# A change to a kernel

A Trainium2 kernel in raw Bass. Each change is traced through the code before it is run; then its result is given, and at the end why.

## The inputs

From the reference program:

~~~python
D_MODEL = 1024
BATCH = 1
SEQ = 128
DEPTH = 2
DEC_BATCH = 1
DEC_SEQ = 512
PAST_LEN = 128
GRID_W = 64
HEAD_DIM = 64
N_GROUPS = 4
GROUP_WIDTH = D_MODEL // N_GROUPS
N_HEADS = GROUP_WIDTH // HEAD_DIM
D_FF = ((8 * D_MODEL // 3 + 255) // 256) * 256
N_MOD = 9
GLA_RANK = 16
GLA_TAU = 16.0
CHUNK = 64
Q_BLOCK = 128
NA_KH = 8
NA_KW = 16
NA_QC = 16
NA_KCB = NA_QC + NA_KW
ROPE_BASE = 10000.0
EPS = 1e-6
SPLIT_SIZES = (GROUP_WIDTH,) * 4 + (2 * GLA_RANK,) + (GROUP_WIDTH,) * 3 + (GROUP_WIDTH,) * 4 + (2 * N_HEADS, 2 * N_HEADS) + (GROUP_WIDTH,) * 4
N_IN = sum(SPLIT_SIZES)
SPLIT_POINTS = tuple(int(s) for s in np.cumsum(SPLIT_SIZES)[:-1])
kernel_name = 'hybrid_diffusion_step'
~~~

The reference program's inputs, by name, type and shape:

~~~text
x_prompt: float32 [1, 128, 1024]
x_sample: float32 [1, 512, 1024]
cache_na_k: float32 [1, 2, 4, 128, 64]
cache_na_v: float32 [1, 2, 4, 128, 64]
state_gla: float32 [1, 2, 2, 4, 64, 64]
state_mlstm_C: float32 [1, 2, 2, 4, 64, 64]
state_mlstm_n: float32 [1, 2, 2, 4, 64]
state_mlstm_m: float32 [1, 2, 2, 4]
state_ret: float32 [1, 2, 2, 4, 64, 64]
c: float32 [1, 1024]
c_ctx: float32 [1024]
w_mod: float32 [2, 1024, 9216]
b_mod: float32 [2, 9216]
norm_w: float32 [2, 6, 1024]
ffn_w1: float32 [2, 2, 1024, 2816]
ffn_w3: float32 [2, 2, 1024, 2816]
ffn_w2: float32 [2, 2, 2816, 1024]
w_in: float32 [2, 1024, 3888]
w_out: float32 [2, 1024, 1024]
gla_w_a2: float32 [2, 2, 16, 256]
gla_b_a: float32 [2, 2, 256]
gla_norm_w: float32 [2, 64]
na_rpb: float32 [2, 4, 15, 31]
mlstm_b_i: float32 [2, 2, 4]
mlstm_b_f: float32 [2, 2, 4]
ret_decay: float32 [2, 2, 4]
ret_norm_w: float32 [2, 64]
~~~

## The kernel

This version passes the check below. Parts that the changes do not touch are left out, as marked.

~~~python
import concourse.bass as bass
from concourse import mybir
from contextlib import ExitStack
FP = mybir.dt.float32
FR = mybir.dt.float32r
ALU = mybir.AluOpType
ACT = mybir.ActivationFunctionType
AXX = mybir.AxisListType.X
P = 128
DM = 1024
KT = DM // P
SEQ, DEC = 128, 512
NTOK = SEQ + DEC
NT = NTOK // P
HALF = NTOK // 2
DEPTH = 2
FF = 2816
FT = FF // P
HD = 64
NH = 4
GW = NH * HD
EPS = 1e-6
BANK = 512
GF_T = FT // 2
SLOTS = 2
SLOT_W = 2 * DM
QSCALE = HD ** -0.5
TAU = 16.0
NEG = -1e30
ROWS, GRID_W, WIN = DEC // 64, 64, 16
SW = 2 * (HD + 1)
MOD_U = 3 * KT // 2
# ... lines 33 to 37 left out
U_D = U_A + 4
U_B = U_D + 4
# ... lines 40 to 62 left out
def build(nc, I, O):
    ctx = ExitStack()
    with ctx:
        def sb(name, words):
            return ctx.enter_context(nc.sbuf_tensor(name, [P, words], FP))
# ... lines 68 to 80 left out
        rstd = sb("rstd", NTOK)
        small = sb("small", 256)
        def split_sb(name, words):
            return ctx.enter_context(nc.sbuf_tensor(name, [P, 2, words], FR))
        h2 = split_sb("h2", KT * NTOK)[:, :, :].rearrange("p s (k n) -> p s k n", k=KT)
        w_split = [split_sb(f"wsplit{i}", SLOT_W) for i in range(SLOTS)]
        ARENA_W = 20736
        arena_at = -(-nc.sbuf_base // 32) * 32
        arena = sb("arena", ARENA_W)
        a2 = nc.alloc_sbuf_tensor_at("hidden", [P, 2, GF_T * NTOK], FR, offset=arena_at)[:, :, :]\
            .rearrange("p s (k n) -> p s k n", k=GF_T)
        ps = ctx.enter_context(nc.psum_tensor("ps", [P, 8 * BANK], FP))
# ... lines 93 to 95 left out
        def W(name, parts=P):
            a, w = PARAMS[name]
            return par[0:parts, a:a + w]
        def area(a, w):
            return arena[:, a:a + w]
        def tiles(ap, n):
            return ap.rearrange("p (t n) -> p t n", t=n)
        sqb = area(2 * GF_T * NTOK, NTOK)
        mrow = area(2 * GF_T * NTOK + NTOK, 256)
        yT = tiles(area(ARENA_W - KT * NTOK, KT * NTOK), KT)
        OT = tiles(area(0, 1280), NT)
        FM = tiles(area(1280, 2560), 4)
        TM0 = 3840
        T0 = TM0 + 5140
# ... lines 110 to 125 left out
        kTok = area(TM0 + 2580, 1280)
        ktC = area(TM0 + 3860, 1280)
        Wk = area(T0 + 3624, 1280)
        Bk = area(TM0 + 2560, 1280)
        QM = tiles(area(TM0, 1280), 2)
        KM = tiles(area(T0 + 4904, 1280), 2)
        wa2 = area(TM0 + 3840, 4 * P)
        Va = area(ARENA_W - 2560, 1280)
        Ga = area(TM0 + 1280, 1280)
        RQK = tiles(area(ARENA_W - 5120, 2560), NT)
        rot1 = tiles(area(TM0, 2560), NT)
        rot2 = tiles(area(T0, 2560), NT)
        Vd = area(TM0 + 2560, 1280)
        Gd = area(TM0 + 3840, 1280)
        ktD = area(T0 + 5160, 1280)
# ... lines 141 to 147 stand in the diff
        ident, ones = C("ident"), C("ones")
        causal = C("causal").rearrange("p (z i) -> p z i", z=2)
        anti = C("anti").rearrange("p (z i) -> p z i", z=2)
# ... lines 151 to 163 left out
        acc_add = sem("acc_add")
# ... lines 165 to 171 left out
        na_out = sem("na_out")
        m_out = sem("m_out")
        unit_done = sem("unit_done")
        unit_evac = sem("unit_evac")
        par_loaded = sem("par_loaded")
        mod_ready = sem("mod_ready")
        sq_ready = sem("sq_ready")
# ... lines 179 to 229 left out
        UD = lambda n: n + 1 + SLOTS
        EV = lambda n: n + 1 + 2
# ... lines 232 to 234 left out
        half = lambda n: (n % 2) * 4 * BANK
        G_C, G_A, G_D = 0, 1, 2
        CAT_TURNS = range(5, 11)
        R = lambda g, z, t: (g * 2 + z) * NT + t + 1
# ... lines 239 to 260 left out
        with nc.Fori(0, DEPTH) as l:
            with nc.Block() as block:
                @block.sync
                def _(sp):
                    sp.dma_start(par[:, :], I["par"][l]).then_inc(par_loaded, 16)
                    def load(n, words, src, i=0, du=2, ds=2):
                        if n - SLOTS in SPLIT:
                            sp.wait_ge(split_done, i * ds + SD(n - SLOTS))
                        else:
                            sp.wait_ge(unit_done, i * du + UD(n - SLOTS))
                        sp.dma_start(slot_ap(n, words), src).then_inc(loaded[slot(n)], 16)
# ... lines 272 to 306 left out
                def _(pool):
                    def split(n, words, i=0, du=2):
                        pool.wait_ge(loaded[slot(n)], i * (8 * du) + use(n))
                        k = SPLIT.index(n)
                        if k >= SLOTS:
                            pool.wait_ge(unit_done, i * du + UD(SPLIT[k - SLOTS]))
                        pool.sem_inc(split_begun, 1)
                        w, src = split_ap(n, words), slot_ap(n, words)
                        nc.gpsimd.tensor_scalar(w[:, 0], src, 1.0, 1.0, ALU.mult, ALU.mult).then_inc(pool_hi, 1)
# ... lines 316 to 339 left out
                def _(pe):
                    mm = pe.matmul
                    pe.sem_inc(unit_done, SLOTS)
                    def claim(n, i=0, du=2):
                        pe.wait_ge(split_done, i * 2 + SD(n))
                        pe.wait_ge(unit_evac, i * du + (n + 1))
                        return half(n)
                    def three_pass(out, w, x, first, last):
                        mm(out, w[0], x[0], start=first, stop=False)
                        mm(out, w[0], x[1], start=False, stop=False)
                        return mm(out, w[1], x[0], start=False, stop=last)
                    def mod(n, i=0, du=2):
                        pe.wait_ge(loaded[slot(n)], i * (8 * du) + use(n))
                        pe.wait_ge(unit_evac, i * du + (n + 1))
                        w = tiles(slot_ap(n, SLOT_W), KT)
                        for k in range(KT):
                            last = mm(ps[0:2, half(n):half(n) + 256], cond[:, k, :], w[:, k, :],
                                      start=k == 0, stop=k == KT - 1)
                        last.then_inc(unit_done, 1)
                    def mod_turn(n, q, i=0):
                        pe.wait_ge(mrow_ready, i + (q + 1))
                        pe.sem_inc(turn_begun, 1)
                        for m in range(2):
                            c = half(n) + BANK + 2 * m
                            last = pe.transpose(ps[:, c:c + 2], mrow[0:2, m * P:(m + 1) * P], ident[0:2, 0:2])
# ... lines 365 to 378 stand in the diff
                        last.then_inc(ss_done, 1)
                        if fill:
                            fill()
                        pe.wait_ge(rstd_ready, v + 1)
                    def feature_major(base, w, x, cols=P, between=None, need=None):
                        nk = w.shape[2]
                        for a in range(2):
                            for k in range(nk):
                                if need and a == 0:
                                    need(k)
                                last = three_pass(ps[0:cols, base + a * BANK:base + a * BANK + HALF],
                                                  (w[:, 0, k, :], w[:, 1, k, :]),
                                                  [x[:, p, k, a * HALF:(a + 1) * HALF] for p in range(2)],
# ... lines 392 to 395 left out
                    def first_products(s, base, blocks):
# ... lines 397 to 404 left out
                        last.then_inc(unit_done, 1)
# ... lines 406 to 408 left out
                    def up(n, i=0, du=2, between=None):
# ... lines 410 to 414 left out
                        feature_major(base + 2 * BANK, value, h2).then_inc(unit_done, 1)
                    def down(n, i=0, between=None, need=None):
                        base = claim(n, i)
                        w = split_ap(n, GF_T * P).rearrange("p s (f c) -> p s f c", f=GF_T)
                        feature_major(base, w, a2, between=between, need=need).then_inc(unit_done, 1)
# ... lines 420 to 456 left out
                    def features(n, need=None):
# ... lines 458 to 461 left out
                        last.then_inc(unit_done, 1)
                    def tokens(n):
# ... lines 464 to 470 left out
                        last.then_inc(unit_done, 1)
# ... lines 472 to 477 left out
                    def scan_group(g, z, k2, q2, qi, kt, v, vw):
# ... lines 479 to 486 left out
                        def scores(t):
# ... lines 488 to 496 left out
                            for f, a in HEADS:
                                rows = slice(a * HD, (a + 1) * HD)
# ... lines 499 to 553 left out
                    pe.wait_ge(unit_evac, EV(U_C + 3))
# ... lines 555 to 558 left out
                    pe.wait_ge(unit_evac, EV(U_A))
# ... lines 560 to 582 left out
                    pe.wait_ge(unit_evac, EV(U_A + 3))
                    pe.wait_ge(wa2_loaded, 16)
                    for z in range(2):
# ... lines 586 to 594 left out
                        pe.wait_ge(unit_evac, EV(U_D + z))
# ... lines 596 to 606 left out
                    pe.wait_ge(unit_evac, EV(U_D + 3))
# ... lines 608 to 615 left out
                    for z in range(2):
# ... lines 617 to 619 left out
                        scan_group(G_D, z, FM[:, 2:4, :], FM[:, 0:2, :], QD, tiles(ktD, NT), tiles(Vd, NT), HD)
                    pe.wait_ge(ot_done, R(G_D, 1, NT - 1))
                    features(U_B)
# ... lines 623 to 630 stand in the diff
                        t, h = b // NH, b % NH
                        f, a = HEADS[h]
                        if b >= 2:
# ... lines 634 to 645 stand in the diff
                        if b:
                            pe.wait_ge(na_ptc, b)
                        for j in range(1 if b < NH else NT):
                            last = tr(4 * BANK + j * P, SB[b % 2][:, j * P:(j + 1) * P])
                        last.then_inc(na_pt, 1)
                    def na_values(b):
# ... lines 652 to 656 left out
                        o = (6 + b % 2) * BANK
                        for j in range(n):
                            v = vb[:, 0, :] if t == 0 else vb[:, 1 + j, :] if j < NT - 1 else vc
# ... lines 660 to 667 stand in the diff
                            na_scores(b + 2)
                        na_values(b)
                    pe.wait_ge(na_oc, NT * NH)
# ... lines 671 to 681 left out
                def _(act):
# ... lines 683 to 686 left out
                    def norm(v, n0, per):
                        for k in range(KT):
                            if v % 2 == 0:
                                if v:
                                    act.wait_ge(x_ready, KT * (v // 2 - 1) + k + 1)
                                last = fn(yT[:, k, :], xT[:, k, :], ACT.Square)
# ... lines 693 to 699 stand in the diff
                                act.drain()
                                if k == 0:
                                    act.wait_ge(mod_ready, v // 2 + 1)
                                for c, cols in enumerate((slice(0, SEQ), slice(SEQ, NTOK))):
                                    last = fn(yT[:, k, cols], yT[:, k, cols], ACT.Copy,
                                              scale=gg_all[:, v // 2, k, c:c + 1])
# ... lines 706 to 708 left out
                        fn(halves(rstd[:, :]), acc(2 * BANK), ACT.Ln, scale=1.0 / DM, bias=eps)
                        act.drain()
                        fn(rstd[:, :], rstd[:, :], ACT.Exp, scale=-0.5).then_inc(rstd_ready, 1)
                    def modulate(s):
                        for k in range(KT):
                            act.wait_ge(hmul_ready, KT * s + k + 1)
                            for c, cols in enumerate((slice(0, SEQ), slice(SEQ, NTOK))):
                                last = fn(h2[:, 0, k, cols], yT[:, k, cols], ACT.Identity,
                                          bias=modS[:, 3 * KT * s + k, c:c + 1])
                            last.then_inc(h_hi, 1)
                    def ffn(s, j):
                        def one(n, i2, f, count, per):
                            act.wait_ge(a_lo, i2 * per + (count + 1))
                            act.wait_ge(unit_done, i2 * 2 + UD(n))
                            fn(halves(rstd[:, :]), acc(half(n)), ACT.Silu).then_inc(silu_done, 1)
                            act.wait_ge(unit_evac, i2 * 2 + EV(n))
                            fn(f, rstd[:, :], ACT.Copy).then_inc(a_hi, 1)
                        act.preload_act_table_set("silu_and_others")
                        if s:
                            act.wait_ge(na_out, 32)
                            act.wait_ge(st_out, 6 * 16)
                            act.wait_ge(m_out, 16)
                        for grp in range(2):
                            n = U_FFN[s] + grp * GRP_U[s]
                            c = j * FT + grp * GF_T
                            hi = a2[:, 0].rearrange("p k n -> p (k n)")
                            if s == 0:
                                with act.Fori(0, GF_T) as i:
                                    one(n + 1, i, hi[:, bass.ds(i * NTOK, NTOK)], c, 1)
                            else:
                                with act.Fori(0, GF_T // 2) as i:
                                    for u in range(2):
                                        one(n + u, i, hi[:, bass.ds(i * (2 * NTOK) + u * NTOK, NTOK)], c + u, 2)
                                one(n + GF_T - 1, 0, a2[:, 0, GF_T - 1, :], c + GF_T - 1, 0)
                    def three(dst, base):
                        for a in (0, 512, 1024):
                            w = min(512, 1280 - a)
                            last = fn(dst[:, a:a + w], ps[:, base + a:base + a + w], ACT.Copy)
                        return last
                    def softplus(buf, n):
                        act.drain()
                        fn(buf, buf, ACT.Exp, scale=-1.0)
                        act.drain()
                        return fn(buf, buf, ACT.Ln, bias=1.0)
                    def head_rstd(c):
# ... lines 754 to 756 left out
                        act.drain()
                        fn(small[:, 64:84], small[:, 64:84], ACT.Exp, scale=-0.5).then_inc(nrm_out, 1)
# ... lines 759 to 765 left out
                    def evac(n, dst, scale=1.0):
                        act.wait_ge(unit_done, UD(n))
                        act.wait_ge(unit_evac, EV(n - 1))
                        fn(dst, tiles(ps[:, half(n):half(n) + NT * GW], NT), ACT.Copy, scale=scale)\
                            .then_inc(unit_evac, 1)
                    def state_in(g, z):
# ... lines 772 to 774 left out
                        src = I["st_c"][l, z] if g == G_C else I["st_ad"][l, 0 if g == G_A else 1, z]
                        act.dma_start(Sin[:, order(z)[0], :, 0:w], src).then_inc(init_loaded, 16)
                    def state_out(g, z):
                        w = SW if g == G_C else P
                        act.wait_ge(t_done, R(g, z, 0))
                        act.dma_start((O["mc"], O["gla"], O["ret"])[g][l, z], Tst[:, 0, :, 0:w]).then_inc(st_out, 16)
# ... lines 781 to 795 left out
                    act.dma_start(O["mm"][l], small[0:64, 0:1]).then_inc(m_out, 16)
# ... lines 797 to 799 left out
                    fn(GM[0:64, :], GM[0:64, :], ACT.Exp, scale=-1.0).then_inc(gate_exp, 1)
# ... lines 801 to 804 left out
                    fn(small[:, 24:44], ps[:, 7 * BANK:7 * BANK + 20], ACT.Copy).then_inc(gate_cols, 1)
# ... lines 806 to 813 left out
                    act.wait_ge(unit_evac, EV(U_C + 3))
# ... lines 815 to 818 left out
                    for z in range(2):
# ... lines 820 to 828 left out
                        fn(small[:, 96:126], small[:, 96:126], ACT.Exp, scale=1.0 / TAU).then_inc(ae_ready, 1)
# ... lines 830 to 834 left out
                    act.wait_ge(unit_evac, EV(U_A + 3))
# ... lines 836 to 847 left out
                    for z in range(2):
                        for h, (f, a) in enumerate(HEADS):
                            fn(Dm[:, z, a, f, :], diff[:, z, :], ACT.Exp, scale=lg[:, 4 * z + h:4 * z + h + 1])
                        for f in range(2):
                            fn(qdec[:, z, f, :], prow[:, z, :], ACT.Exp, scale=lg[:, 8 + 2 * z + f:9 + 2 * z + f])
                    fn(small[:, 160:168], small[:, 160:168], ACT.Exp)
                    fn(small[:, 168:172], lg[:, 8:12], ACT.Exp, scale=float(P)).then_inc(dec_ready, 1)
                    for t in range(NT):
                        act.wait_ge(rt_done, t + 1)
                        b = (t % 2) * BANK
                        fn(FM[:, :, t * P:(t + 1) * P], tiles(ps[:, b:b + BANK], 4), ACT.Copy).then_inc(rt_evac, 1)
                    for z in range(2):
                        state_in(G_D, z)
                        state_out(G_D, z)
                    act.wait_ge(unit_evac, EV(U_D + 3))
                    head_rstd(2)
                    fn(Gd, Gd, ACT.Silu).then_inc(act_gate, 1)
# ... lines 865 to 871 stand in the diff
                        n = P if b < NH else NTOK
                        act.wait_ge(na_max, b + 1)
                        fn(SB[b % 2][:, 0:n], SB[b % 2][:, 0:n], ACT.Exp, bias=small[:, 176 + b:177 + b],
                           accum_out=small[:, 200 + b:201 + b]).then_inc(na_e, 1)
                    def turned(b):
                        n = P if b < NH else NTOK
# ... lines 878 to 880 left out
                        for a in range(0, n, BANK):
                            w = min(BANK, n - a)
                            last = fn(PT[:, a:a + w], ps[:, 4 * BANK + a:4 * BANK + a + w], ACT.Copy)
# ... lines 884 to 889 left out
                            probs(b + 2)
                        if b in CAT_TURNS:
                            cat_upper(b - CAT_TURNS[0])
                    concat(4, 4 * BANK)
                    cat_upper(6)
                    cat_upper(7)
                    norm(3, U_OUT, 2)
                    norm(4, 0, 1)
                    modulate(2)
                    ffn(2, 1)
                    norm(5, U_ALL - KT, 1)
                @block.vector
                def _(dve):
                    V = nc.vector
                    dve.sem_inc(unit_evac, 2)
# ... lines 905 to 909 left out
                    bmod = W("bmod")
                    normw = tiles(W("normw"), 6)
                    def mod_rows(n, i2):
                        dve.wait_ge(unit_done, i2 * 2 + UD(n))
                        V.tensor_copy(mrow[0:2, :], ps[0:2, half(n):half(n) + 256]).then_inc(mrow_ready, 1)
                    def mod_cols(n, q, i1=0):
                        dve.wait_ge(mtr_done, i1 + (q + 1))
                        m = i1 * 2 + 2 * q
                        V.tensor_tensor(modS[:, bass.ds(m, 2), :], tiles(ps[:, half(n) + BANK:half(n) + BANK + 4], 2),
                                        par[:, bass.ds(m + PARAMS["bmod"][0], 2)]
                                        .unsqueeze(2).to_broadcast([P, 2, 2]), ALU.add).then_inc(unit_evac, 1)
                    def mod_scales(s):
                        m0 = 3 * KT * s
                        g = lambda i: normw[:, i, :].unsqueeze(2).to_broadcast([P, KT, 2])
                        V.scalar_tensor_tensor(gg_all[:, s], modS[:, m0 + 2 * KT:m0 + 3 * KT, :],
                                               1.0 if s == 1 else 0.5, g(2 * s + 1), ALU.mult, ALU.mult)
# ... lines 926 to 937 stand in the diff
                        dve.wait_ge(rstd_ready, 2 * s + 1)
                        parts = tuple(enumerate((slice(0, SEQ), slice(SEQ, NTOK))))
                        for k in range(KT + 1):
                            if k < KT:
                                for c, cols in parts:
                                    last = V.scalar_tensor_tensor(yT[:, k, cols], xT[:, k, cols],
                                                                  gs_all[:, s, k, c:c + 1], rstd[:, cols],
                                                                  ALU.mult, ALU.mult)
                                last.then_inc(hmul_ready, 1)
                            if k:
                                m = k - 1
                                dve.wait_ge(h_hi, KT * s + m + 1)
                                for c, cols in parts:
                                    last = V.scalar_tensor_tensor(h2[:, 1, m, cols], yT[:, m, cols],
# ... lines 952 to 954 left out
                    def norm_out(s):
                        dve.wait_ge(rstd_ready, 2 * s + 2)
                        for k in range(KT + 1):
                            if k < KT:
                                dve.wait_ge(y_scaled, KT * s + k + 1)
                                V.tensor_tensor(yT[:, k, :], yT[:, k, :], rstd[:, :], ALU.mult).then_inc(y_norm, 1)
# ... lines 961 to 964 left out
                    def ffn(s, j):
                        lo, hi = (a2[:, p].rearrange("p k n -> p (k n)") for p in (1, 0))
                        def one(n, i2, at, count, per):
                            dve.wait_ge(silu_done, i2 * per + (count + 1))
                            V.tensor_tensor(halves(rstd[:, :]), halves(rstd[:, :]), acc(half(n) + 2 * BANK), ALU.mult)\
                                .then_inc(unit_evac, 1)
# ... lines 971 to 973 left out
                        def down(n, i2, dst, grp):
                            dve.wait_ge(unit_done, i2 * 2 + UD(n))
# ... lines 976 to 980 left out
                            last.then_inc(unit_evac, 1)
                        y0 = ARENA_W - KT * NTOK
                        for grp in range(2):
# ... lines 984 to 986 left out
                            if s == 0:
                                mod_rows(n, 0)
                                with dve.Fori(0, GF_T) as i:
                                    mod_cols(n, q, i)
                                    one(n + 1, i, bass.ds(i * NTOK, NTOK), c, 1)
                                    mod_rows(n + 2, i)
                                mod_cols(n + 2 * GF_T, q + GF_T)
                                n += GF_T + MOD_U
                            else:
                                with dve.Fori(0, GF_T // 2) as i:
                                    for u in range(2):
                                        one(n + u, i, bass.ds(i * (2 * NTOK) + u * NTOK, NTOK), c + u, 2)
                                one(n + GF_T - 1, 0, slice((GF_T - 1) * NTOK, GF_T * NTOK), c + GF_T - 1, 0)
                                n += GF_T
# ... lines 1001 to 1014 stand in the diff
                        dst = dst.rearrange("p k n -> p (k n)").rearrange("p (a n) -> p a n", a=4)
                        if scale is None:
                            last = V.tensor_copy(dst, src)
                        else:
                            last = V.tensor_scalar(dst, src, scale, None, ALU.mult)
                        last.then_inc(unit_evac, 1)
                    def evac_tokens(n, dst, scale=1.0):
                        dve.wait_ge(unit_done, UD(n))
                        src = ps[:, half(n):half(n) + NT * GW]
                        if len(dst.shape) == 4:
                            src = src.rearrange("p (t h e) -> p t h e", t=NT, h=NH)
                        else:
                            src = tiles(src, NT)
                        V.tensor_scalar(dst, src, scale, None, ALU.mult).then_inc(unit_evac, 1)
                    def scan_group(g, z, bmask, decay):
                        def attention(t):
# ... lines 1031 to 1053 left out
                            V.tensor_tensor(Asb[t % 2], pr, m, ALU.mult).then_inc(a_done, 1)
                        def output(t):
                            dve.wait_ge(o_done, R(g, z, t))
                            o = (6 + t % 2) * BANK
                            if g == G_C:
# ... lines 1059 to 1061 left out
                                else:
# ... lines 1063 to 1066 left out
                                    dve.drain()
                                    V.tensor_tensor(CT[:, t], CT[:, t], out, ALU.add).then_inc(ot_done, 1)
                            elif z == 0:
                                V.tensor_copy(OT[:, t, :], ps[:, o:o + GW]).then_inc(ot_done, 1)
# ... lines 1071 to 1091 left out
                        for a, b in zip(o[:-1], o[1:]):
                            dve.drain()
# ... lines 1094 to 1098 left out
                        if g == G_A:
                            dve.drain()
# ... lines 1101 to 1111 left out
                    def cat_lower(k):
                        dve.wait_ge(cat_hi, k + 1)
                        V.tensor_tensor(h2[:, 1, k, :], catP[k // 2][:, k % 2, :], h2[:, 0, k, :].bitcast(FP),
                                        ALU.subtract).then_inc(cat_split, 1)
                    def head_norm(c, w, gate, centred):
                        heads = [P, NT * NH, HD]
                        sq = Tq
                        dve.drain()
                        if centred:
                            V.reduce_sum(small[:, 64:84], OTh, axis=AXX)
                            dve.drain()
                            V.tensor_scalar(small[:, 64:84], small[:, 64:84], 1.0 / HD, None, ALU.mult)
                            dve.drain()
                            V.tensor_tensor(OTh, OTh, small[:, 64:84].unsqueeze(2).to_broadcast(heads), ALU.subtract)
                            dve.drain()
                        dve.wait_ge(st_out, 16 * 2 * (c + 1))
                        V.tensor_tensor(sq, OTh, OTh, ALU.mult)
                        dve.drain()
                        V.reduce_sum(small[:, 64:84], sq, axis=AXX).then_inc(nrm_in, 1)
                        dve.wait_ge(nrm_out, c)
                        V.tensor_tensor(OTh, OTh, small[:, 64:84].unsqueeze(2).to_broadcast(heads), ALU.mult)
                        dve.drain()
                        V.tensor_tensor(OTh, OTh, w.unsqueeze(1).to_broadcast(heads), ALU.mult)
                        dve.drain()
                        dve.wait_ge(act_gate, c + 1)
                        V.tensor_tensor(OTh, OTh, gate.rearrange("p (a e) -> p a e", e=HD), ALU.mult)\
# ... lines 1138 to 1147 stand in the diff
                    dve.drain()
                    mod_scales(0)
                    norm_in(0)
                    ffn(0, 0)
                    dve.drain()
# ... lines 1153 to 1156 left out
                    dve.wait_ge(unit_done, UD(U_GATES))
                    b0 = half(U_GATES)
                    gb = W("gb")
# ... lines 1160 to 1163 left out
                    V.tensor_scalar(halves(GY[0:64, :]), acc(b0 + 2 * BANK)[0:64], gb[0:64, 1:2], None, ALU.add)\
                        .then_inc(unit_evac, 1)
                    dve.drain()
# ... lines 1167 to 1174 left out
                    dve.drain()
                    V.tensor_tensor(GY[0:64, :], GY[0:64, :], GK[0:64, :], ALU.subtract)
                    dve.drain()
# ... lines 1178 to 1187 left out
                    dve.drain()
# ... lines 1189 to 1198 left out
                    dve.drain()
                    V.tensor_copy(rlast[r0], GY[r0, P - 1::P])
                    V.tensor_copy(small[32:36, 10:10 + NT], GY[r1, 0::P])
                    dve.drain()
# ... lines 1203 to 1206 left out
                    V.tensor_tensor(wprev, rlast, mprev, ALU.add).then_inc(gate_log, 1)
                    dve.wait_ge(gate_cols, 1)
                    for z in range(2):
                        if z:
                            dve.wait_ge(u_done, R(G_C, 0, NT - 1))
                        V.tensor_tensor(ktC.rearrange("p (t h e) -> p t h e", t=NT, h=NH),
                                        kTok.rearrange("p (t h e) -> p t h e", t=NT, h=NH),
                                        GT[:, :, 3, z * 32:z * 32 + NH].unsqueeze(3).to_broadcast([P, NT, NH, HD]),
                                        ALU.mult).then_inc(kt_ready, 1)
                        scan_group(G_C, z, C("blockn"),
                                   lambda f, t: small[:, 24 + (2 * z + f) * NT + t:25 + (2 * z + f) * NT + t])
                        dve.drain()
# ... lines 1219 to 1222 left out
                        dve.drain()
                        V.tensor_tensor(dt, dt, GT[:, :, 2, z * 32:z * 32 + NH], ALU.max)
                        dve.drain()
                        V.reciprocal(d, d)
                        dve.drain()
# ... lines 1228 to 1231 left out
                        else:
                            V.tensor_tensor(num, num, inv, ALU.mult)
                            dve.drain()
                            V.tensor_tensor(o4, o4, num, ALU.add)
                        dve.drain()
                    dve.wait_ge(act_gate, 1)
                    V.tensor_tensor(OT, OT, tiles(Oc, NT), ALU.mult).then_inc(fin_ready, 1)
# ... lines 1239 to 1241 left out
                    for z in range(2):
                        dve.wait_ge(asp_done, z + 1)
                        V.scalar_tensor_tensor(Wk, QM.rearrange("p f n -> p (f n)"), 0.0, Wk, ALU.min, ALU.subtract)
                        dve.drain()
# ... lines 1246 to 1249 left out
                        dve.drain()
# ... lines 1251 to 1259 left out
                        V.tensor_tensor(KM, KM, FM[:, 2:4, :], ALU.mult).then_inc(aqk_ready, 1)
# ... lines 1261 to 1264 left out
                    dve.drain()
# ... lines 1266 to 1276 left out
                    dve.drain()
                    V.tensor_tensor(RQK, rot1, rot2, ALU.add).then_inc(rot_ready, 1)
# ... lines 1279 to 1281 left out
                    dve.drain()
                    V.tensor_tensor(lg, lg, small[:, 144:156], ALU.subtract)
                    dve.drain()
# ... lines 1285 to 1293 left out
                    V.tensor_tensor(dm, dm, causal.unsqueeze(2).to_broadcast([P, 2, 4, P]), ALU.mult)
                    dve.wait_ge(rt_evac, NT)
                    for z in range(2):
                        if z:
                            dve.wait_ge(o_done, R(G_D, 0, NT - 1))
                        V.tensor_tensor(ktD.rearrange("p (t h e) -> p t h e", t=NT, h=NH),
                                        RQK[:, :, GW:2 * GW].rearrange("p t (h e) -> p t h e", h=NH),
                                        small[:, 160 + 4 * z:164 + 4 * z].unsqueeze(1).unsqueeze(3)
                                        .to_broadcast([P, NT, NH, HD]), ALU.mult)
                        V.tensor_tensor(QD.rearrange("p f (t i) -> p f t i", t=NT),
                                        FM[:, 0:2, :].rearrange("p f (t i) -> p f t i", t=NT),
                                        qdec[:, z].unsqueeze(2).to_broadcast([P, 2, NT, P]), ALU.mult)\
# ... lines 1306 to 1317 stand in the diff
                        c = (h % 2) * 2 * BANK
                        s = SB[b % 2]
                        dve.wait_ge(na_s, b + 1)
                        if b >= 2:
                            dve.wait_ge(na_pt, b - 1)
                        if t == 0:
                            V.tensor_copy(s[:, 0:P], ps[:, c:c + P]).then_inc(na_read, 1)
                            n = P
                        else:
                            m = (h * 14 + 6 - 2 * (t - 1)) * HD
                            V.tensor_tensor(s[:, 0:DEC], ps[:, c:c + DEC], rpb[:, m:m + DEC], ALU.add)
                            V.tensor_copy(s[:, DEC:NTOK], ps[:, c + BANK:c + BANK + P]).then_inc(na_read, 1)
                            n = NTOK
                        dve.drain()
                        V.tensor_reduce(out=small[:, 176 + b:177 + b], in_=s[:, 0:n], op=ALU.max, axis=AXX,
                                        negate=True).then_inc(na_max, 1)
                    def na_outp(b):
# ... lines 1335 to 1337 left out
                        dve.drain()
                        o = (6 + b % 2) * BANK
                        last = V.tensor_scalar(OT[:, t, h * HD:(h + 1) * HD], ps[:, o:o + HD],
                                               small[:, 220 + b:221 + b], None, ALU.mult)
# ... lines 1342 to 1350 left out
                    dve.drain()
                    dve.sem_inc(fin_ready, 1)
                    cat_lower(6)
                    cat_lower(7)
# ... lines 1355 to 1363 stand in the diff
                    norm_out(2)
            nums = sorted(s.num for s in sems)
            assert nums == list(range(nums[0], nums[-1] + 1))
            nc.sync.sem_clear(range(nums[0], nums[-1] + 1))
            nc.all_engine_barrier()
        with nc.Block() as block:
            @block.sync
            def _(sp):
                sp.dma_start(O["y"], xT).then_inc(y_out, 16)
                sp.wait_ge(y_out, 16)
def constants():
# ... lines 1375 to 1390 left out
    lo = np.clip(q - WIN // 2, 0, GRID_W - WIN)
# ... lines 1392 to 1403 left out
def lay_out(v):
# ... lines 1405 to 1454 left out
    for h in range(NH):
        fa, a = h // 2, h % 2
        rows, cols = slice(a * HD, (a + 1) * HD), slice(a * HD, (a + 1) * HD)
# ... lines 1458 to 1467 left out
OUTS = {"y": (P, KT, NTOK), "nak": (DEPTH, P, 2, P), "nav": (DEPTH, P, GW), "gla": (DEPTH, 2, P, 2, P),
        "ret": (DEPTH, 2, P, 2, P), "mc": (DEPTH, 2, P, 2, SW), "mm": (DEPTH, 64, 1)}
def kernel(**inputs):
# ... lines 1471 to 1475 left out
    I = {k: nc.dram_tensor("in_" + k, a.shape, FP, kind="ExternalInput").ap() for k, a in arrays.items()}
    O = {k: nc.dram_tensor("out_" + k, s, FP, kind="ExternalOutput").ap() for k, s in OUTS.items()}
# ... lines 1478 to 1481 left out
    nak = o["nak"].reshape(DEPTH, 2, HD, 2, P).transpose(0, 3, 1, 4, 2).reshape(1, DEPTH, NH, P, HD)
# ... lines 1483 to 1486 left out
    mm = np.stack([o["mm"][:, 0:NH, 0], o["mm"][:, 32:32 + NH, 0]], 1)[None]
# ... lines 1488 to 1491 left out
~~~

## The check

Each version is built for the chip and then run in the instruction-level simulator with its race detector on. The run must end, and the outputs must be finite and agree with the reference within bounds. A version can fail by a data race, a semaphore race, a deadlock, NaN or inf, wrong values, a read of memory that it has not written, or a refusal by the build. The simulator fills memory that was never written with NaN and refuses most reads of bytes that still belong to an earlier tile.

## Change 1, to the kernel above

~~~diff
--- before.py
+++ after.py
@@ -141,7 +141,12 @@
         QD = tiles(area(TM0, 1280), 2)
         Dm = area(T0 + 3624, 1024).rearrange("p (z a f i) -> p z a f i", z=2, a=2, f=2)
         qdec = area(T0 + 4648, 512).rearrange("p (z f i) -> p z f i", z=2, f=2)
-        Vn = area(TM0, 1280)
+        qk2 = nc.alloc_sbuf_tensor_at("na_qk", [P, 2, 4 * NTOK], FR, offset=arena_at + 4 * 1280)[:, :, :]\
+            .rearrange("p s (f n) -> p s f n", f=4)
+        kc2 = nc.alloc_sbuf_tensor_at("na_kc", [P, 2, 2 * P], FR, offset=arena_at + 4 * 6400)[:, :, :]\
+            .rearrange("p s (f n) -> p s f n", f=2)
+        knew = tiles(area(6912, 2 * P), 2)
+        Vn = area(T0 + 5504, 1280)
         SB = [area(T0 + NTOK * i, NTOK) for i in (0, 1)]
         PT = area(T0 + 1280, NTOK)
         rpb = area(T0 + 1920, NH * 14 * HD)
@@ -365,14 +370,14 @@
                         last.then_inc(mtr_done, 1)
                     def sums(v, n, fill=None):
                         pe.wait_ge(unit_evac, EV(n - 1))
-                        if v % 2 == 0:
+                        if v and v % 2 == 0:
                             for k in range(KT):
                                 pe.wait_ge(sq_ready, KT * v + k + 1)
                                 for a in range(2):
                                     last = mm(ps[:, (2 + a) * BANK:(2 + a) * BANK + HALF], ones, yT[:, k, a * HALF:(a + 1) * HALF],
                                               start=k == 0, stop=k == KT - 1)
                         else:
-                            pe.wait_ge(acc_add, KT * (v // 2 + 1))
+                            pe.wait_ge(acc_add, KT * ((v + 1) // 2 + 1))
                             for a in range(2):
                                 last = mm(ps[:, (2 + a) * BANK:(2 + a) * BANK + HALF], ones, rstd[:, a * HALF:(a + 1) * HALF],
                                           start=True, stop=True)
@@ -623,8 +628,6 @@
                     concat(3)
                     features(U_B + 1)
                     tokens(U_B + 2)
-                    pe.wait_ge(unit_evac, EV(U_B + 2))
-                    kc = tiles(W("kc"), 2)
                     vc = W("vc")
                     vb = tiles(Vn, NT)
                     def na_scores(b):
@@ -634,12 +637,14 @@
                             pe.wait_ge(na_read, b - 1)
                         rows = slice(a * HD, (a + 1) * HD)
                         c = a * 2 * BANK
-                        q = FM[rows, f, t * P:(t + 1) * P]
+                        q = [qk2[rows, p, f, t * P:(t + 1) * P] for p in range(2)]
+                        def keys(c, k):
+                            return three_pass(ps[:, c:c + k[0].shape[-1]], q, k, True, True)
                         if t == 0:
-                            last = mm(ps[:, c:c + P], q, FM[rows, 2 + f, 0:P], start=True, stop=True)
+                            last = keys(c, [qk2[rows, p, 2 + f, 0:P] for p in range(2)])
                         else:
-                            mm(ps[:, c:c + DEC], q, FM[rows, 2 + f, P:NTOK], start=True, stop=True)
-                            last = mm(ps[:, c + BANK:c + BANK + P], q, kc[rows, f, :], start=True, stop=True)
+                            keys(c, [qk2[rows, p, 2 + f, P:NTOK] for p in range(2)])
+                            last = keys(c + BANK, [kc2[rows, p, f, :] for p in range(2)])
                         last.then_inc(na_s, 1)
                     def na_turn(b):
                         pe.wait_ge(na_e, b + 1)
@@ -660,8 +665,10 @@
                             last = mm(ps[:, o:o + HD], PT[:, j * P:(j + 1) * P], v[:, h * HD:(h + 1) * HD],
                                       start=j == 0, stop=j == n - 1)
                         last.then_inc(na_o, 1)
+                    pe.wait_ge(unit_evac, EV(U_B + 1))
                     na_scores(0)
                     na_scores(1)
+                    pe.wait_ge(unit_evac, EV(U_B + 2))
                     for b in range(NT * NH):
                         na_turn(b)
                         if b + 2 < NT * NH:
@@ -693,7 +700,7 @@
                             else:
                                 act.wait_ge(unit_evac, EV(n0 + k // per))
                                 if k:
-                                    act.wait_ge(acc_add, KT * (v // 2) + k)
+                                    act.wait_ge(acc_add, KT * (v // 2 + 1) + k)
                                 last = fn(sqb, yT[:, k, :], ACT.Square)
                             last.then_inc(sq_ready, 1)
                             if v % 2:
@@ -865,7 +872,7 @@
                     concat(3)
                     act.dma_start(rpb, I["rpb"][l]).then_inc(rpb_loaded, 16)
                     act.wait_ge(unit_evac, EV(U_B + 2))
-                    act.dma_start(O["nak"][l], FM[:, 2:4, 0:P]).then_inc(na_out, 16)
+                    act.dma_start(O["nak"][l], knew).then_inc(na_out, 16)
                     act.dma_start(O["nav"][l], Vn[:, 0:GW]).then_inc(na_out, 16)
                     ln_exp()
                     def probs(b):
@@ -926,12 +933,13 @@
                         V.scalar_tensor_tensor(gs_all[:, s], modS[:, m0 + KT:m0 + 2 * KT, :], 1.0, g(2 * s),
                                                ALU.add, ALU.mult).then_inc(mod_ready, 1)
                     def add_square(v, k, i=0):
-                        dve.wait_ge(sq_ready, i * 2 + (KT * (2 * v + 1) + k + 1))
+                        dve.wait_ge(sq_ready, i * 2 + (KT * v + k + 1))
+                        sq = sqb if v else yT[:, k, :]
                         if k == 0:
-                            last = V.tensor_copy(rstd[:, :], sqb)
+                            last = V.tensor_copy(rstd[:, :], sq)
                         else:
-                            dve.wait_ge(acc_add, i * 2 + (KT * v + k))
-                            last = V.tensor_tensor(rstd[:, :], rstd[:, :], sqb, ALU.add)
+                            dve.wait_ge(acc_add, i * 2 + (KT * ((v + 1) // 2) + k))
+                            last = V.tensor_tensor(rstd[:, :], rstd[:, :], sq, ALU.add)
                         last.then_inc(acc_add, 1)
                     def norm_in(s):
                         dve.wait_ge(mod_ready, s + 1)
@@ -1001,14 +1009,14 @@
                             for u in range(2):
                                 down(n + u, 0, yT[:, u, :], grp)
                             if grp:
-                                add_square(s, 0)
+                                add_square(2 * s + 1, 0)
                             with dve.Fori(0, KT // 2 - 1) as i:
                                 for u in range(2):
                                     down(n + 2 + u, i, arena[:, bass.ds(i * (2 * NTOK) + (y0 + (2 + u) * NTOK), NTOK)],
                                          grp)
                                     if grp:
-                                        add_square(s, 1 + u, i)
-                        add_square(s, KT - 1)
+                                        add_square(2 * s + 1, 1 + u, i)
+                        add_square(2 * s + 1, KT - 1)
                     def evac_features(n, dst, scale=None):
                         dve.wait_ge(unit_done, UD(n))
                         src = ps[:, half(n):half(n) + 4 * BANK].rearrange("p (a n) -> p a n", a=4)[:, :, 0:HALF]
@@ -1138,10 +1146,14 @@
                             .then_inc(fin_ready, 1)
                     Tq = area(T0, 1280).rearrange("p (a e) -> p a e", e=HD)
                     mod_rows(0, 0)
-                    with dve.Fori(0, MOD_U // 2 - 1) as i:
-                        for u in range(2):
-                            mod_cols(u, u, i * 2)
-                            mod_rows(1 + u, i)
+                    for a, b in ((0, 2), (2, MOD_U // 2 - 1)):
+                        with dve.Fori(0, b - a) as i:
+                            for u in range(2):
+                                mod_cols(2 * a + u, 2 * a + u, i * 2)
+                                mod_rows(2 * a + 1 + u, i)
+                        if a == 0:
+                            for k in range(KT):
+                                add_square(0, k)
                     mod_cols(MOD_U - 2, MOD_U - 2)
                     mod_rows(MOD_U - 1, 0)
                     mod_cols(MOD_U - 1, MOD_U - 1)
@@ -1306,12 +1318,26 @@
                             .then_inc(kt_ready, 1)
                         scan_group(G_D, z, C("block"), lambda f, t: small[:, 168 + 2 * z + f:169 + 2 * z + f])
                     head_norm(2, W("rnw"), Gd, True)
-                    evac_features(U_B, FM[:, 0:2, :], QSCALE)
-                    evac_features(U_B + 1, FM[:, 2:4, :])
-                    evac_tokens(U_B + 2, tiles(Vn, NT))
+                    kc = tiles(W("kc"), 2)
+                    V.tensor_copy(kc2[:, 0], kc)
+                    def evac_split(n, f, scale):
+                        dve.wait_ge(unit_done, UD(n))
+                        src = ps[:, half(n):half(n) + 4 * BANK].rearrange("p (a n) -> p a n", a=4)[:, :, 0:HALF]
+                        hi, lo = (qk2[:, p, f:f + 2, :].rearrange("p k n -> p (k n)")
+                                  .rearrange("p (a n) -> p a n", a=4) for p in range(2))
+                        V.tensor_scalar(hi, src, scale, None, ALU.mult)
+                        if f:
+                            V.tensor_copy(knew, src[:, 0::2, 0:P])
+                        dve.drain()
+                        V.scalar_tensor_tensor(lo, src, scale, hi.bitcast(FP), ALU.mult, ALU.subtract)\
+                            .then_inc(unit_evac, 1)
+                    evac_split(U_B, 0, QSCALE)
+                    V.tensor_tensor(kc2[:, 1], kc, kc2[:, 0].bitcast(FP), ALU.subtract)
                     dve.wait_ge(rpb_loaded, 16)
                     r3 = rpb.rearrange("p (m c) -> p m c", c=HD)
                     V.tensor_tensor(r3, r3, C("namask").unsqueeze(1).to_broadcast([P, 14 * NH, HD]), ALU.add)
+                    evac_split(U_B + 1, 2, 1.0)
+                    evac_tokens(U_B + 2, tiles(Vn, NT))
                     dve.drain()
                     def na_in(b):
                         t, h = b // NH, b % NH
@@ -1355,9 +1381,9 @@
                     for q in range(4):
                         evac_features(U_OUT + q, yT[:, 2 * q:2 * q + 2, :])
                         for k in range(max(0, 2 * q - 2), 2 * q):
-                            add_square(1, k)
+                            add_square(3, k)
                     for k in (KT - 2, KT - 1):
-                        add_square(1, k)
+                        add_square(3, k)
                     norm_out(1)
                     norm_in(2)
                     ffn(2, 1)
~~~

### Trace

1. The hunks, in order.
   - Arena names: new `qk2`, `kc2` (FR) and `knew`; `Vn` moves from `area(TM0, 1280)` to `area(T0 + 5504, 1280)`.
   - PE `sums`: v = 0 uses the pre-added row in `rstd`; the `acc_add` thresholds shift.
   - PE attention: `na_scores` becomes three passes over `qk2`/`kc2`, and the waits on `unit_evac` move.
   - ACT `norm`: the `acc_add` threshold shifts.
   - ACT output: the `nak` DMA reads `knew`.
   - DVE `add_square`: indexed by v, and reads `yT` when v = 0.
   - DVE `ffn`: calls pass `2 * s + 1`.
   - DVE start: the mod loop is split in two, with eight `add_square(0, k)` between.
   - DVE attention: `evac_split`, the `kc2` writes, and a reordered `rpb` add.
   - DVE tail: `add_square(3, k)`.

2. Arena words. TM0 = 3840 and T0 = 3840 + 5140 = 8980.
   - `qk2` has 2·4·640 = 5120 words: 1280..6400.
   - `kc2` has 512 words: 6400..6912. `knew`: 6912..7168.
   - SB: 8980..10260. PT: 10260..10900. `rpb` has 4·14·64 = 3584 words: 10900..14484.
   - New `Vn`: 14484..15764, starting exactly where `rpb` ends.
   - `sqb` = `area(2 * GF_T * NTOK, NTOK)`, GF_T = 11: 14080..14720. `mrow`: 14720..14976.
   - `yT` = 20736 − 5120: 15616..20736.

   `Vn` therefore overlaps `sqb` in 14484..14720 and `yT` in 15616..15764. Step 8 follows both. The place of `catP` is in lines left out and is not judged.

3. Mod loop. MOD_U = 12, so the old loop made 5 trips; the new ones make 2 and 3. Second loop, i = 0, u = 0: `mod_cols(4, 4, 0)` waits `mtr_done` ≥ 5 and has m = 8. The old trip i = 2 had i1 = 4, q = 0: wait 5, m = 8. `mod_rows(5, 0)` waits `UD(5)`; the old one waited 4 + UD(1), the same value. Last trip, i = 2, u = 1: q = 5, i1 = 4, wait 10, m = 18, as for old i = 4. Halves keep their parity because 2a = 4. Closed.

4. Counts of `acc_add` and `sq_ready`.
   - v = 0: DVE waits `sq_ready` ≥ k + 1, and `acc_add` ≥ k for k ≥ 1, so the accumulation into `rstd` is ordered. It ends at 8, and `sums` waits KT·(0 + 1) = 8.
   - v = 1: DVE waits `sq_ready` ≥ 8 + k + 1 and `acc_add` ≥ 8 + k; ACT waits 8·(0 + 1) + k before rewriting `sqb`; `sums` waits 16.
   - v = 3: `acc_add` base 16, ACT 16 + k, `sums` 24. v = 5: base 24, ACT 24 + k, `sums` 32.

   Could the early squares deadlock? ACT's v = 0 squares read `xT` with no wait on modulation (`if v:` is false), so DVE is released without PE's later units. `norm_in(0)` rewrites `yT` only after `rstd_ready`. Closed.

5. The first half of `kc2` is written before DVE waits for any U_B unit. That half, 6400..6656, lies in `Vd` = `area(TM0 + 2560, 1280)`, 6400..7680. Are PE's reads of `Vd` finished? DVE's last `output(t)` waits `o_done, R(G_D, 1, NT - 1)`. The Trainium skill states that matmuls complete in program order, so that covers all issued before it. The last state product's place in PE order is left out. However, the printed `dve.wait_ge(o_done, R(G_D, 0, NT - 1))` guards a rewrite of `ktD`, which that same product reads, so the o count is used as covering it. No failure is shown. `Gd` is 7680..8960, clear of `kc2` and `knew`.

6. `evac_split`. `hi` is written, then `dve.drain()`, then `lo` = src·scale − hi. Shapes are [P, 4, 320] on both sides. `src[:, 0::2, 0:P]` takes the first 128 tokens of each feature tile, [P, 2, 128], matching `knew`. `kc2[:, 1]` reads `kc2[:, 0]` after the drain inside the first `evac_split`. `knew` precedes a drain and the U_B + 2 increment that ACT awaits. `qk2` covers FM and QD, whose PE readers precede `features(U_B)` on PE; DVE first waits `UD(U_B)`. The scale, sign and three products agree with a split fp32 product. Closed.

7. PE's first scores now run before EV(U_B + 2). They write banks 0 and 2. Are those the halves still being evacuated? Each first-FFN group takes 11 + 12 + 8 = 31 units, starting at 12, so two groups end at 74. With one gates unit and four each for C, A and D, U_B = 87: U_B + 1 is even (banks 0–3) and U_B + 2 is odd (banks 4–7). The unit constants are left out, but the printed strides fit this. The wait on EV(U_B + 1) then frees banks 0–3, and EV(U_B + 2) precedes `na_turn` into bank 4. No fault shown.

8. The new place of `Vn` has one more reader: `act.dma_start(O["nav"][l], Vn[:, 0:GW]).then_inc(na_out, 16)`. It reads words 14484..14740. Who next writes those words?
   - DVE's `evac_features(U_OUT + q, yT...)` starts at 15616, beyond the DMA's slice. PE's reads of the rest of `Vn` precede the output units, whose `unit_done` DVE waits for.
   - ACT's `norm(3, U_OUT, 2)` has v odd, so it runs `fn(sqb, yT[:, k, :], ACT.Square)` into 14080..14720. That overlaps the DMA source in 14484..14720, 236 words per partition.

9. Is the DMA's completion awaited before that Square? The printed path in `norm` waits `unit_evac, EV(n0 + k // per)` and, for k ≥ 1, `acc_add`. For k = 0 the only wait is `unit_evac`, raised by DVE for PE's output unit. That proves PE's reads of `Vn`, not the DMA's. The printed wait on this DMA is `act.wait_ge(na_out, 32)` inside `ffn` under `if s:`, reached at `ffn(2, 1)`. ACT's sequence is `norm(3, ...)`, `norm(4, ...)`, `modulate(2)`, then `ffn(2, 1)`, so the wait follows the write.

   Does issuing the DMA from ACT order it? The skill's DMA page says the ordering available is the completion semaphore; the issuing queue gives none. Could DVE have learnt of it? Its printed lines between attention and U_OUT name no `na_out`; short gaps there are left out. At the old address, 3840..5120, the next writer was the hidden buffer `a2` (0..14080), for which the wait in `ffn` was early enough. The move takes `Vn` out of that wait's reach.

10. The `nak` DMA reads `knew`, 6912..7168, inside `a2`, so `ffn`'s wait still protects it. `mrow` is not written between attention and the layer-end barrier by any printed line. The `rpb` add still waits `rpb_loaded`, and the new order makes no cycle: PE's U_B + 2 needs EV(U_B), which DVE gives before it waits for `rpb`.

11. Weighing. Counts, layouts and split arithmetic hold. The fault found is the unordered pair: the `nav` DMA read of `Vn[:, 0:GW]` against ACT's `sqb` write in `norm(3)`. Attention takes long enough that values would probably be right, but on the printed lines nothing orders the pair, in either layer. A race report is the forecast; the residual doubt is a wait on `na_out` in an omitted line.

Verdict before the run: it fails with a data race (chance of passing: 17 in 100).

### Result

The version failed with a data race.

~~~text
RaceCondition: Single-core race (core 0)
WRITE(arena) without proper synchronization with prior op READ(arena) that updates na_out to 32, but this WRITE only waited on na_out >= 0. The prior op is SDMA packets on HWDGE queue of Activation (qActDynamicHW) engines 0,1,2,3,4,5,6,7,8,9,10,11,12,13,14,15 (#17 on engine 0).
Prior Instruction I-7456 : ACT DMACopy out=[dt.float32@out_nav_set:R[Activation_tmp_7453][[256, 128], [1, 256]], R64[Activation_bcreg1_lo:Activation_bcreg1_hi]] in=[dt.float32@arena_set+14484:[[20736, 128], [1, 256]], R64[Activation_bcreg1_lo:Activation_bcreg1_hi]] queue=qActDynamicHW mode=Copy oob_is_err=True cce_op=AluOpType.bypass single_packet=False ant_dge_precooked=True  update:S[na_out]+=16
Current Instruction I-7590 : ACT Activation wait:S[unit_evac]>=93 out=[dt.float32@arena_set+14080:[[20736, 128], [1, 640]]] in=[dt.float32@arena_set+15616:[[20736, 128], [1, 640]], 0, 1, 0] func=ActivationFunctionType.Square  update:S[sq_ready]++1
~~~

## Trying a fix

Step 9 already names this pair: the READ at arena_set+14484, 256 words wide, is the `nav` DMA of `Vn[:, 0:GW]`, and the WRITE at arena_set+14080 is the `sqb` Square of `norm(3, U_OUT, 2)`, which waited for `unit_evac` and not for `na_out` 32.

~~~diff
--- before.py
+++ after.py
@@ -901,4 +901,5 @@
                     cat_upper(6)
                     cat_upper(7)
+                    act.wait_ge(na_out, 32)
                     norm(3, U_OUT, 2)
                     norm(4, 0, 1)
~~~

The two DMAs add 16 each, so 32 means that both have landed before the first Square writes `sqb`. ACT issued both before attention and they wait for nothing later, so no cycle arises; the layer-end clear resets the count. The addresses and counts of the change stay. The remaining risk is a fault that the race hid: an overlap of the new `Vn` or of `qk2` with a buffer in a left-out line, or values in the later norms. Chance of passing: 88 in 100.

The patched version passed the check.

The run confirms that a wait on `na_out` before `norm(3, U_OUT, 2)` closes the race and that no further fault shows in the check; the patched version was not run on a chip. The patch cures the fault and keeps the whole change. It gives up any overlap of the two DMAs with `norm(3)`. The wait in `ffn(2, 1)` is now redundant. The odd branch of `norm`, at v = 3 and k = 0, would also serve.

## Why change 1 failed

The deciding rule is the Trainium skill's DMA page: the completion semaphore is the ordering an author has, and issuing from ACT gives none. Before the change, the wait in `ffn` stood ahead of the next writer of `Vn`'s words, the hidden buffer `a2`. A chip is exposed too: a late DMA would store squares in `O["nav"]`. Whether it is ever that late is not run.

The trace in hindsight. Steps 8 and 9 decided it, and both hold. The message's `na_out >= 0` settles the doubt about a hidden wait in left-out lines. Its `unit_evac` >= 93 gives U_OUT = 90, which fits step 7's U_B = 87, derived there from the printed strides because the unit constants are left out.

Step 5 rested on an inferred place of the last state product; the patched version keeps that code and passed in the simulator. Step 2 did not list that `Vn` also covers `mrow`, 14720 to 14976; step 10 found no printed writer of it in that stretch. Nor did it list `ktD`, 14140 to 15420; the `scan_group` calls on PE that read `ktD` stand before `features(U_B)`, and DVE waits for `UD(U_B + 2)` before it writes `Vn`.

To carry over. When a buffer that a DMA reads is moved in a hand-laid arena, list the later writers of the new words and check that each of them, and not only the writer of the old words, is ordered after that DMA's read, as here by a wait on its completion semaphore, on the writer's own engine or through another engine that has waited.
